# A change to a kernel

A Trainium2 kernel in raw Bass. Each change is traced through the code before it is run; then its result is given, and at the end why.

## The inputs

From the reference program:

~~~python
D_MODEL = 1024
BATCH = 1
SEQ = 128
DEPTH = 1
DEC_BATCH = 1
DEC_SEQ = 512
PAST_LEN = 256
GRID_W = 64
NA_HEADS = 8
HEAD_DIM = 64
NA_WIDTH = NA_HEADS * HEAD_DIM
WIN_ROWS = 8
WIN_COLS = 16
POOL_WINDOWS = (2, 4, 8, 16)
N_POOL_GROUPS = 4
POOL_GROUP_DIM = 128
POOL_WIDTH = N_POOL_GROUPS * POOL_GROUP_DIM
POOL_OUT_DIM = D_MODEL // N_POOL_GROUPS
N_EXPERTS = 16
CAPACITY_FACTOR = 2
D_EXPERT = 2752
N_MOD = 6
Q_BLOCK = 128
IN_WIDTH = 3 * NA_WIDTH + POOL_WIDTH + 2 * D_MODEL
EPS = 1e-6
NEG_INF = -1e30
kernel_name = "hybrid_na_pool_ecmoe_diffusion_step"
_drawn_inputs = setup_inputs
def setup_inputs(seed: int = 0) -> dict:
    key = jax.random.key(seed)
    ks = jax.random.split(key, 24)
    def nrm(k, shape, s):
        return jax.random.normal(k, shape, jnp.float32) * s
    return {
        'x_prompt': nrm(ks[0], (BATCH, SEQ, D_MODEL), 1.0),
        'x_sample': nrm(ks[1], (DEC_BATCH, DEC_SEQ, D_MODEL), 1.0),
        'cache_k': nrm(ks[2], (DEC_BATCH, DEPTH, PAST_LEN, NA_HEADS, HEAD_DIM), 1.0),
        'cache_v': nrm(ks[3], (DEC_BATCH, DEPTH, PAST_LEN, NA_HEADS, HEAD_DIM), 1.0),
        'c': nrm(ks[4], (DEC_BATCH, D_MODEL), 1.0),
        'c_ctx': nrm(ks[5], (D_MODEL,), 1.0),
        'norm1_g': 1.0 + nrm(ks[6], (DEPTH, D_MODEL), 0.02),
        'norm2_g': 1.0 + nrm(ks[7], (DEPTH, D_MODEL), 0.02),
        'w_ada': nrm(ks[8], (DEPTH, D_MODEL, N_MOD * D_MODEL), 0.5 * D_MODEL ** -0.5),
        'b_ada': nrm(ks[9], (DEPTH, N_MOD * D_MODEL), 0.02),
        'w_in': nrm(ks[10], (DEPTH, D_MODEL, IN_WIDTH), D_MODEL ** -0.5),
        'q_norm_g': 1.0 + nrm(ks[11], (DEPTH, HEAD_DIM), 0.02),
        'k_norm_g': 1.0 + nrm(ks[12], (DEPTH, HEAD_DIM), 0.02),
        'rpb': nrm(ks[13], (DEPTH, NA_HEADS, 2 * WIN_ROWS - 1, 2 * WIN_COLS - 1), 0.1),
        'w_att_proj': nrm(ks[14], (DEPTH, NA_WIDTH, D_MODEL), NA_WIDTH ** -0.5),
        'w_pool': nrm(ks[15], (DEPTH, N_POOL_GROUPS, POOL_GROUP_DIM, POOL_OUT_DIM), POOL_GROUP_DIM ** -0.5),
        'pool_scale': 1.0 + nrm(ks[16], (DEPTH, D_MODEL), 0.02),
        'w_out': nrm(ks[17], (DEPTH, D_MODEL, D_MODEL), D_MODEL ** -0.5),
        'w_router': nrm(ks[18], (DEPTH, D_MODEL, N_EXPERTS), D_MODEL ** -0.5),
        'w_gate_e': nrm(ks[19], (DEPTH, N_EXPERTS, D_MODEL, D_EXPERT), D_MODEL ** -0.5),
        'w_up_e': nrm(ks[20], (DEPTH, N_EXPERTS, D_MODEL, D_EXPERT), D_MODEL ** -0.5),
        'w_down_e': nrm(ks[21], (DEPTH, N_EXPERTS, D_EXPERT, D_MODEL), D_EXPERT ** -0.5),
    }
def setup_inputs(seed=0):
    import zlib
    import numpy as np
    out = dict(_drawn_inputs(seed))
    spreads = {}
    factors = {'cache_k': 5.817,
     'cache_v': 4.794,
     'norm1_g': 2.865,
     'norm2_g': 8.0,
     'q_norm_g': 8.0,
     'k_norm_g': 3.116,
     'rpb': 200.0,
     'pool_scale': 8.0}
    for name, (base, spread) in spreads.items():
        noise = np.random.default_rng([zlib.crc32(name.encode()), seed]).standard_normal(out[name].shape)
        drawn = base * np.exp(spread * noise) if base else spread * noise
        out[name] = __import__('jax').numpy.asarray(drawn.astype(out[name].dtype))
    for name, factor in factors.items():
        out[name] = (out[name] * factor).astype(out[name].dtype)
    return out
~~~

## The kernel

This version passes the check below. Parts that the changes do not touch are left out, as marked.

~~~python
from contextlib import ExitStack
import numpy as np
import concourse.bass as bass
from concourse import mybir
D = 1024
KD = D // 128
LAT, CTX = 512, 128
TOK = LAT + CTX
NT = TOK // 128
GRID_W, GRID_R = 64, 8
H, DH = 8, 64
PAST = 256
NE = 16
F = 2752
CAP_L, CAP_C = 2 * LAT // NE, 2 * CTX // NE
SLOTS = CAP_L + CAP_C
FC = 512
NCH = -(-F // FC)
NFB = -(-F // 128)
RING = 6
SLOT = KD * 512
PIECE = SLOT // 2
WBUF = 3
STREAM = 3
EPS = 1e-6
UNITS = 4 * H
WINDOW_BASE = (0, 8, 24, 32)
BIAS_VARIANT = (0, 1, 1, 2)
POOL_HALO = 8
ADA1 = [("ada", n) for n in range(4)]
QKV = [("in", 1), ("in", 0), ("in", 2)]
GATES = [("in", n) for n in range(3, 8)]
ADA2 = [("ada", n) for n in range(4, 12)]
TAIL = [("att", 0), ("out", 0), ("out", 1)]
CHUNKS = ADA1 + QKV + GATES + ADA2 + TAIL
C_QKV, C_GATES, C_ADA2, C_TAIL = 4, 7, 12, 20
USES = [len([i for i in range(len(CHUNKS)) if i % STREAM == s]) if s < STREAM else 0 for s in range(RING)]
def width(c):
    return min(FC, F - c * FC)
def fblocks(c):
    w = width(c)
    n = 128 if w % 128 == 0 else w // 2
    return [(f, n) for f in range(0, w, n)]
ORDER = [("gate", 0), ("up", 0)]
for _c in range(1, NCH):
    ORDER += [("gate", _c), ("up", _c), ("down", _c - 1)]
ORDER += [("down", NCH - 1)]
PIECES = []
for _j, (_kind, _c) in enumerate(ORDER):
    if _kind == "down":
        _n = len(fblocks(_c))
        PIECES += [(_j, _kind, _c, b, 2) for b in range(0, _n, 2)]
    elif width(_c) * KD <= PIECE:
        PIECES += [(_j, _kind, _c, 0, KD)]
    else:
        PIECES += [(_j, _kind, _c, b, KD // 2) for b in (0, KD // 2)]
NP = len(PIECES)
assert NP % WBUF == 0 and len(ORDER) % RING == 0
FIRST = {p[1:3]: min(i for i, q in enumerate(PIECES) if q[1:3] == p[1:3]) for p in PIECES}
LAST = {p[1:3]: max(i for i, q in enumerate(PIECES) if q[1:3] == p[1:3]) for p in PIECES}
SCATTER_AT = 2
def step_kernel(nc, a, out):
    f32, f32r, u32 = mybir.dt.float32, mybir.dt.float32r, mybir.dt.uint32
    ALU = mybir.AluOpType
    ACT = mybir.ActivationFunctionType
    AX = mybir.AxisListType.X
    ds = bass.ds
    w_ada = a["w_ada"][0].rearrange("(k p) n -> p k n", p=128)
    w_in = a["w_in"][0].rearrange("(k p) n -> p k n", p=128)
    w_att = a["w_att_proj"][0].rearrange("(k p) n -> p k n", p=128)
    w_out = a["w_out"][0].rearrange("(k p) n -> p k n", p=128)
    w_gate = a["w_gate_e"][0].rearrange("e (k p) f -> e p k f", p=128)
    w_up = a["w_up_e"][0].rearrange("e (k p) f -> e p k f", p=128)
    w_down = a["w_down_e"][0]
    xs = a["x_sample"][0].rearrange("(r j c) d -> r c j d", r=GRID_R, j=4)
    ys = out["y_sample"][0].rearrange("(r j c) d -> r c j d", r=GRID_R, j=4)
    rpb_flat = a["rpb"][0].rearrange("h r c -> (h r c)").rearrange("(a n) -> a n", a=1)
    NR = H * 15 * 31
    with ExitStack() as ctx:
        top = [-(-nc.sbuf_base // 64) * 64]
        def place(name, offset, shape, dt=f32):
            return nc.alloc_sbuf_tensor_at(name, shape, dt, offset=offset)
        def sb(name, shape, dt=f32):
            n = 4 * int(np.prod(shape[1:]))
            top[0] += -(-n // 32) * 32
            return place(name, top[0] - -(-n // 32) * 32, shape, dt)
        def sem(name):
            return ctx.enter_context(nc.semaphore(name))
        rpb_pad = nc.dram_tensor("rpb_pad", [1, NR + 32], f32, kind="Internal").ap()
        xn_rows = nc.dram_tensor("xn_rows", [TOK, D], f32, kind="Internal").ap()
        x = sb("x", [128, NT, D])
        keep = sb("keep", [128, 128])
        vecT = sb("vecT", [128, 90])
        modT = sb("modT", [128, 48, 2])
        scale1 = sb("scale1", [128, 8, 2])
        scale2 = sb("scale2", [128, 8, 2])
        small = sb("small", [128, 160])
        gates = sb("gates", [SLOTS, NE + 2])
        places = sb("places", [SLOTS, NE + 2])
        places_int = sb("places_int", [SLOTS, NE + 2], u32)
        place_now = sb("place_now", [SLOTS, 1], u32)
        shared = top[0]
        ring = place("ring", shared, [128, RING * SLOT])
        behind = shared + 4 * RING * SLOT
        mixer = place("mixer", shared, [128, RING * SLOT + 2 * WBUF * PIECE])
        w_hi = place("w_hi", behind, [128, WBUF, PIECE], f32r)
        w_lo = place("w_lo", behind + 4 * WBUF * PIECE, [128, WBUF, PIECE], f32r)
        behind += 8 * WBUF * PIECE
        misc = place("misc", behind, [128, 4640])
        hT_all = place("hT_all", behind + 4 * 4640, [128, KD, TOK])
        end_of_mixer = behind + 4 * (4640 + KD * TOK)
        top[0] = behind
        x_rows = sb("x_rows", [SLOTS, D])
        xe_hi = sb("xe_hi", [128, KD, SLOTS], f32r)
        xe_lo = sb("xe_lo", [128, KD, SLOTS], f32r)
        hid = sb("hid", [SLOTS, 2, FC])
        hT_hi = sb("hT_hi", [128, 2, 4, SLOTS], f32r)
        hT_lo = sb("hT_lo", [128, 2, 4, SLOTS], f32r)
        y_f = sb("y_f", [128, D])
        y_hi = sb("y_hi", [SLOTS, D], f32r)
        y_lo = sb("y_lo", [SLOTS, D], f32r)
        back = sb("back", [SLOTS, TOK], f32r)
        iota = sb("iota", [SLOTS, TOK])
        gate2_row = sb("gate2_row", [SLOTS, D])
        assert max(top[0], end_of_mixer) <= nc.sbuf_usable_end
        slots = [ring[:, s * SLOT:(s + 1) * SLOT] for s in range(RING)]
        stream = [mixer[:, s * SLOT:(s + 1) * SLOT] for s in range(STREAM)]
        xe_f = y_f[:, 0:KD * SLOTS].rearrange("p (k s) -> p k s", s=SLOTS)
        def at(buf, start, *shape):
            n = 1
            for s in shape:
                n *= s
            v = buf[:, start:start + n]
            if len(shape) == 2:
                return v.rearrange("p (a b) -> p a b", b=shape[1])
            if len(shape) == 3:
                return v.rearrange("p (a b c) -> p a b c", b=shape[1], c=shape[2])
            return v
# ... lines 139 to 195 left out
        ps = ctx.enter_context(nc.psum_tensor("ps", [128, 8, 512], f32))
# ... lines 197 to 228 left out
        dve_step = sem("dve_step")
        hi_ready, lo_ready, pieces_used = sem("hi_ready"), sem("lo_ready"), sem("pieces_used")
        slots_refilled, gathers_begun = sem("slots_refilled"), sem("gathers_begun")
        place_ready, gathered, xe_turned = sem("place_ready"), sem("gathered"), sem("xe_turned")
        xe_scaled, xe_mod, xe_high, xe_ready = sem("xe_scaled"), sem("xe_mod"), sem("xe_high"), sem("xe_ready")
        silu_ready, h_done, h_turned = sem("silu_ready"), sem("h_done"), sem("h_turned")
        h_high, hT_ready = sem("h_high"), sem("hT_ready")
        y_scaled, y_high, y_ready = sem("y_scaled"), sem("y_high"), sem("y_ready")
        back_ready, scattered, added = sem("back_ready"), sem("scattered"), sem("added")
        block = ctx.enter_context(nc.Block())
        def chunk_read(i):
            if i < C_QKV:
                return mod_done, i + 1
            if i < C_GATES:
                return proj_done, NT * (i - C_QKV + 1)
            if i < C_ADA2:
                return gate_done, 4 * (i - C_GATES + 1)
            if i < C_TAIL:
                return mod_done, C_QKV + i - C_ADA2 + 1
            return (branches_done, KD) if i == C_TAIL else (out_done, NT)
        def chunk_slot(i):
            return stream[i % STREAM].rearrange("p (k n) -> p k n", n=512)
        def expert_dst(j):
            kind, c = ORDER[j]
            n = D if kind == "down" else width(c)
            blocks = len(fblocks(c)) if kind == "down" else KD
            return slots[j % RING][:, 0:blocks * n].rearrange("p (b n) -> p b n", n=n)
        def load_expert(eng, e, j, free_at=None):
            kind, c = ORDER[j]
            dst = expert_dst(j)
            if free_at is not None:
                eng.wait_ge(lo_ready, free_at)
                eng.sem_inc(slots_refilled, 1)
            if kind == "down":
                n = fblocks(c)[0][1]
                dst = dst[0:n]
                src = w_down[ds(e, 1), c * FC:c * FC + width(c), :].rearrange("e (b p) n -> (e p) b n", p=n)
            else:
                w = w_gate if kind == "gate" else w_up
                src = w[ds(e, 1), :, :, c * FC:c * FC + width(c)].rearrange("e p k f -> (e p) k f")
            eng.dma_start(dst, src).then_inc(slot_loaded[j % RING], 16)
        def arrived(e, j):
            return e * (16 * (len(ORDER) // RING)) + 16 * (USES[j % RING] + j // RING + 1)
        def piece_shape(p):
            j, kind, c, b0, nb = PIECES[p]
            return (fblocks(c)[0][1], nb * D) if kind == "down" else (128, nb * width(c))
        def piece(p):
            j, kind, c, b0, nb = PIECES[p]
            return expert_dst(j)[0:piece_shape(p)[0], b0:b0 + nb, :].rearrange("p b n -> p (b n)")
        def pieces_before(j):
            return len([p for p in PIECES if p[0] < j])
        @block.sync
        def _(sp):
            for r in range(GRID_R):
                sp.dma_start(x[r:128:GRID_R, 0:4, :], xs[r]).then_inc(x_loaded, 16)
            sp.dma_start(x[:, 4, :], a["x_prompt"][0]).then_inc(x_loaded, 16)
            for i, (kind, n) in enumerate(CHUNKS):
                if i >= STREAM:
                    sp.wait_ge(*chunk_read(i - STREAM))
                s = i % STREAM
                if kind == "att":
                    sp.dma_start(stream[s].rearrange("p (k n) -> p k n", n=D), w_att).then_inc(slot_loaded[s], 16)
                else:
                    w = {"ada": w_ada, "in": w_in, "out": w_out}[kind]
                    sp.dma_start(chunk_slot(i), w[:, :, n * 512:(n + 1) * 512]).then_inc(slot_loaded[s], 16)
                if i == 2:
                    sp.dma_start(k_past, a["cache_k"][0, 0].rearrange("(t p) h d -> p t (h d)", p=128)
                                 ).then_inc(past_loaded, 16)
                    sp.dma_start(v_past, a["cache_v"][0, 0].rearrange("(t p) h d -> p t (h d)", p=128)
                                 ).then_inc(past_loaded, 16)
                if i == C_QKV + 1:
                    sp.wait_ge(pad_written, 48)
                    for r in range(GRID_R):
                        for h in range(H):
                            src = bass.AP(rpb_pad.tensor, (h * 15 + 7 - r) * 31, [[1, 16], [31, GRID_R], [1, 48]])
                            sp.dma_start(rpb_wide[r:128:GRID_R, h], src).then_inc(wide_loaded, 16)
                if i == C_GATES + 1:
                    sp.wait_ge(bias_ready, 3)
                    sp.dma_start(w_pool, a["w_pool"][0].rearrange("g p n -> p g n")).then_inc(pool_loaded, 16)
            sp.wait_ge(gate_done, 20)
            sp.dma_start(w_router, a["w_router"][0].rearrange("(k p) n -> p k n", p=128)).then_inc(router_loaded, 16)
            sp.wait_ge(merged, KD)
            for j in (2, 3, 4, 5):
                load_expert(sp, 0, j)
            sp.wait_ge(out_done, NT)
            for j in (0, 1):
                load_expert(sp, 0, j)
            sp.wait_ge(best_ready, 1)
            sp.wait_ge(rows_saved[0], 16 * 3)
            sp.wait_ge(rows_saved[1], 16 * 2)
            sp.dma_start(iota[:, :], a["const_iota"]).then_inc(iota_loaded, 16)
            J = len(ORDER)
            with sp.Fori(0, NE - 1) as e:
                for j in range(RING, J + RING):
                    free_at = e * NP + pieces_before(j - RING + 1)
                    load_expert(sp, e + j // J, j % J, free_at)
            for j in range(RING, J):
                load_expert(sp, NE - 1, j, (NE - 1) * NP + pieces_before(j - RING + 1))
            sp.wait_ge(added, 1 + (NE + 1) * 2 * NT)
            for r in range(GRID_R):
                sp.dma_start(ys[r], x[r:128:GRID_R, 0:4, :]).then_inc(stored, 16)
            sp.dma_start(out["y_prompt"][0], x[:, 4, :]).then_inc(stored, 16)
            sp.wait_ge(stored, 16 * (GRID_R + 1 + 1))
            sp.wait_ge(kstate_stored, 16)
        @block.tensor
        def _(pe):
            mm, tr = nc.tensor.matmul, nc.tensor.transpose
            def chunk_arrived(i):
                pe.wait_ge(slot_loaded[i % STREAM], 16 * (i // STREAM + 1))
# ... lines 338 to 348 left out
            def modulation(i0, i1):
                for i in range(i0, i1):
                    chunk_arrived(i)
                    w = chunk_slot(i)
                    for b in range(4):
                        n = CHUNKS[i][1] * 4 + b
                        for k in range(KD):
                            last = mm(ps[:, 6, 2 * n:2 * n + 2], w[:, k, b * 128:(b + 1) * 128], condT[:, :, k],
                                      start=(k == 0), stop=(k == KD - 1))
                    last.then_inc(mod_done, 1)
# ... lines 359 to 397 left out
            NU = UNITS + 2
# ... lines 399 to 532 left out
            def turn_gathered(e):
                pe.wait_ge(gathered, 16 * (e + 1))
                for d in range(KD):
                    last = tr(ps[:, d // 4 * 2, d % 4 * SLOTS:(d % 4 + 1) * SLOTS], x_rows[:, d * 128:(d + 1) * 128],
                              ident[0:SLOTS, 0:SLOTS])
                last.then_inc(xe_turned, 1)
            def turn_hidden(e, c):
                pe.wait_ge(h_done, e * NCH + c + 1)
                for b, (f, n) in enumerate(fblocks(c)):
                    last = tr(ps[0:n, 6, b * SLOTS:(b + 1) * SLOTS], hid[:, c % 2, f:f + n], ident[0:SLOTS, 0:SLOTS])
                last.then_inc(h_turned, 1)
            def scatter(e, i):
                pe.wait_ge(added, e * 2 * NT + i + 1)
                t, half = divmod(i, 2)
                for n, y in enumerate((y_hi, y_lo)):
                    last = mm(ps[:, 7, :], back[:, t * 128:(t + 1) * 128], y[:, half * 512:(half + 1) * 512],
                              start=(n == 0), stop=(n == 1))
                last.then_inc(scattered, 1)
            pe.wait_ge(gate2_ready, 1)
            turn_gathered(0)
            with pe.Fori(0, NE) as e:
                for p, (j, kind, c, b0, nb) in enumerate(PIECES):
                    hi, lo = w_hi[:, p % WBUF, :], w_lo[:, p % WBUF, :]
                    last_piece = p == LAST[kind, c]
                    if kind == "down":
                        if p == FIRST[kind, c]:
                            pe.wait_ge(hT_ready, e * NCH + c + 1)
                            if c == 0:
                                pe.wait_ge(y_scaled, e + 1)
                        kb = fblocks(c)[0][1]
                        first_of_all, last_of_all = c == 0 and b0 == 0, c == NCH - 1 and last_piece
                        pairs = [(hT_hi, hi), (hT_lo, hi)], [(hT_hi, lo)]
                        for part in range(2):
                            pe.wait_ge((hi_ready, lo_ready)[part], e * NP + p + 1)
                            for b in range(nb):
                                for half in range(2):
# ... lines 569 to 573 left out
                    else:
                        bank, w0 = c % 2 + (2 if kind == "up" else 0), width(c)
                        if p == FIRST[kind, c]:
                            if c < 2:
                                pe.wait_ge(xe_ready, e + 1)
                            else:
                                pe.wait_ge(h_done, e * NCH + c - 1)
                        pairs = [(xe_hi, hi), (xe_lo, hi)], [(xe_hi, lo)]
                        for part in range(2):
                            pe.wait_ge((hi_ready, lo_ready)[part], e * NP + p + 1)
                            for b in range(nb):
                                for n, (h, w) in enumerate(pairs[part]):
                                    last = mm(ps[0:SLOTS, bank, 0:w0], h[:, b0 + b, :], w[:, b * w0:(b + 1) * w0],
                                              start=(b0 + b == 0 and part == 0 and n == 0),
                                              stop=(last_piece and part == 1 and b == nb - 1))
                    last.then_inc(pieces_used, 1)
                    if 0 <= p - SCATTER_AT < 2 * NT:
                        if p == SCATTER_AT:
                            pe.wait_ge(y_ready, e + 1)
                            pe.wait_ge(back_ready, e + 1)
                        scatter(e, p - SCATTER_AT)
# ... lines 595 to 598 left out
                    if (kind, c) == ("down", NCH - 2) and last_piece:
                        turn_hidden(e, NCH - 1)
            pe.wait_ge(y_ready, NE + 1)
            pe.wait_ge(back_ready, NE + 1)
            for i in range(2 * NT):
                scatter(NE, i)
        @block.scalar
        def _(act):
            A = nc.scalar.activation
# ... lines 608 to 629 left out
            for t in range(NT):
                act.wait_ge(x_turned, t + 1)
                b = 2 * (t % 3)
                A(hT[:, :, t * 128:(t + 1) * 128].rearrange("p (a k) n -> p a k n", a=2),
                  ps[:, b:b + 2, :].rearrange("p a (k n) -> p a k n", n=128), ACT.Copy).then_inc(h_copied, 1)
            for t in range(2):
                act.wait_ge(past_turned, t + 1)
                A(kT[:, :, TOK + t * 128:TOK + (t + 1) * 128],
                  ps[:, 7 * t, :].rearrange("p (k n) -> p k n", n=128), ACT.Copy).then_inc(past_ready, 1)
            def turned_out(m):
                act.wait_ge(qk_turned, m + 1)
                dst = (kT, qT)[m // NT][:, :, m % NT * 128:(m % NT + 1) * 128]
                A(dst, ps[:, 4 + m % 2, :].rearrange("p (k n) -> p k n", n=128), ACT.Copy,
                  scale=gT[:, 0, 1 - m // NT:2 - m // NT]).then_inc(qkT_ready, 1)
            for i in range(3 * NT):
# ... lines 645 to 651 left out
                else:
                    A(v_tok[:, i - 2 * NT, :], ps[:, i % 4, :], ACT.Copy).then_inc(v_copied, 1)
                if 1 <= i <= 2 * NT:
                    turned_out(i - 1)
# ... lines 656 to 661 left out
            NU = UNITS + 2
            for u in range(NU + 1):
# ... lines 664 to 676 left out
                if u >= 1:
                    m = u - 1
                    act.wait_ge(probs_turned, m + 1)
                    if m >= 2:
                        act.wait_ge(pv_done, m - 1)
                    A(probsT[m % 2], ps[:, 3 + m % 2, :], ACT.Copy).then_inc(probsT_ready, 1)
            act.wait_ge(halo_ready, 2)
            act.wait_ge(attT_ready, 5)
            for i in range(20):
                act.wait_ge(gate_done, i + 1)
                lat, con = ps[:, i % 3, :], ps[:, 3 + i % 3, 0:CTX]
                if i < 4:
                    A(u_lat[:, i, POOL_HALO:POOL_HALO + LAT].rearrange("p (r c) -> p r c", c=GRID_W),
                      lat.rearrange("p (c r) -> p r c", r=GRID_R), ACT.Copy).then_inc(gate_copied, 1)
                    A(u_ctx[:, i, POOL_HALO:POOL_HALO + CTX], con, ACT.Copy).then_inc(gate_copied, 1)
                else:
                    g = (gaT if i < 12 else gbT)[:, (i - 4) % KD, :]
                    A(g[:, 0:LAT], lat, ACT.Sigmoid).then_inc(gate_copied, 1)
                    A(g[:, LAT:TOK], con, ACT.Sigmoid).then_inc(gate_copied, 1)
            for i in range(4):
                act.wait_ge(row_done, i + 1)
                A(gate1_row[:, i // 2, i % 2 * 512:(i % 2 + 1) * 512], ps[:, 7, :], ACT.Copy).then_inc(row_copied, 1)
            for t in range(NT):
                act.wait_ge(x2_ready, t + 1)
# ... lines 701 to 708 left out
            def high_columns(e):
                act.wait_ge(xe_mod, e + 1)
                A(xe_hi[:, :, :], xe_f, ACT.Copy).then_inc(xe_high, 1)
            def silu(e, c):
                act.wait_ge(pieces_used, WBUF + e * NP + LAST["gate", c] + 1)
                if c < 2:
                    act.wait_ge(h_turned, e * NCH + NCH)
                else:
                    act.wait_ge(h_turned, e * NCH + NCH + c - 1)
                A(hid[:, c % 2, 0:width(c)], ps[0:SLOTS, c % 2, 0:width(c)], ACT.Silu).then_inc(silu_ready, 1)
            def high_hidden(e, c):
                act.wait_ge(h_turned, e * NCH + NCH + c + 1)
                kb, nb = fblocks(c)[0][1], len(fblocks(c))
                A(hT_hi[0:kb, c % 2, 0:nb, :], ps[0:kb, 6, 0:nb * SLOTS].rearrange("p (b s) -> p b s", s=SLOTS),
                  ACT.Copy).then_inc(h_high, 1)
            high_columns(0)
            with act.Fori(0, NE) as e:
                for p, (j, kind, c, b0, nb) in enumerate(PIECES):
                    if p == FIRST[kind, c]:
                        act.wait_ge(slot_loaded[j % RING], arrived(e, j))
                    act.wait_ge(pieces_used, e * NP + p + 1)
                    rows_, n = piece_shape(p)
                    A(w_hi[0:rows_, p % WBUF, 0:n], piece(p), ACT.Copy).then_inc(hi_ready, 1)
                    for cc in range(NCH):
                        if p == min(LAST["gate", cc] + 1, NP - 1):
                            silu(e, cc)
                        if cc < NCH - 1 and p == LAST["up", cc + 1]:
                            high_hidden(e, cc)
                    if p == FIRST["down", NCH - 2] + 1:
                        high_columns(e + 1)
                high_hidden(e, NCH - 1)
                act.wait_ge(y_scaled, e + 2)
                A(y_hi[:, :], y_f[0:SLOTS, :], ACT.Copy).then_inc(y_high, 1)
        @block.vector
        def _(dve):
            V = nc.vector
            steps = [0]
            def then(ins):
                steps[0] += 1
                ins.then_inc(dve_step, 1)
                dve.wait_ge(dve_step, steps[0])
            dve.wait_ge(squared1, NT)
            V.tensor_scalar(ss1, ss1, 1.0 / D, EPS, ALU.mult, ALU.add).then_inc(ms1_ready, 1)
            dve.wait_ge(root1, 1)
            then(V.reciprocal(rs1, rs1))
            for t in range(NT):
                if t >= 2:
                    dve.wait_ge(x_turned, t - 1)
                V.tensor_scalar(xn[t % 2], x[:, t, :], rs1[:, t:t + 1], None, ALU.mult).then_inc(x_normed, 1)
                if t == 0:
                    dve.wait_ge(vec_done, 1)
                    V.tensor_copy(vecT[:, :], ps[:, 7, 0:90]).then_inc(vec_ready, 1)
                    dve.wait_ge(vec_ready, 1)
                    V.tensor_scalar(gT[:, 0, 0:1], vecT[:, 88:89], DH ** -0.5, None, ALU.mult)
                    V.tensor_copy(gT[:, 0, 1:2], vecT[:, 89:90])
                if t == 1:
                    dve.wait_ge(cond_sig, 1)
                    V.tensor_tensor(condT.rearrange("p a k -> p (a k)"), sigT, vecT[:, 0:2 * KD], ALU.mult
                                    ).then_inc(cond_ready, 1)
            b_ada = vecT[:, 40:88]
# ... lines 769 to 771 left out
            then(V.scalar_tensor_tensor(scale1[:, :, :], modT[:, 8:16, :], 1.0,
                                        vecT[:, 16:24].unsqueeze(2).broadcast_to([128, 8, 2]), ALU.add, ALU.mult))
            dve.wait_ge(h_copied, NT)
            for k in range(KD):
                V.tensor_scalar(hT[:, k, 0:LAT], hT[:, k, 0:LAT], scale1[:, k, 0:1], modT[:, k, 0:1], ALU.mult, ALU.add)
                V.tensor_scalar(hT[:, k, LAT:TOK], hT[:, k, LAT:TOK], scale1[:, k, 1:2], modT[:, k, 1:2],
                                ALU.mult, ALU.add).then_inc(h_ready, 1)
            for i in range(2 * NT):
                dve.wait_ge(qk_squared, i + 1)
                then(V.tensor_reduce(ss_qk[i % 2], squares[i % 2].rearrange("p (h d) -> p h d", d=DH), AX, ALU.add))
                V.tensor_scalar(ss_qk[i % 2], ss_qk[i % 2], 1.0 / DH, EPS, ALU.mult, ALU.add).then_inc(qk_ms, 1)
                dve.wait_ge(qk_root, i + 1)
                then(V.reciprocal(rs_qk[i % 2], rs_qk[i % 2]))
                if i >= 2:
                    dve.wait_ge(qk_turned, i - 1)
                V.tensor_tensor(normed[i % 2].rearrange("p (h d) -> p h d", d=DH),
                                ps[:, i % 4, :].rearrange("p (h d) -> p h d", d=DH),
                                rs_qk[i % 2].unsqueeze(2).broadcast_to([128, H, DH]), ALU.mult).then_inc(qk_normed, 1)
                if i == NT - 1:
                    dve.wait_ge(qk_normed, NT)
                    V.tensor_tensor(k_state, normed[i % 2].rearrange("p (h d) -> p h d", d=DH),
                                    kg_row.unsqueeze(1).broadcast_to([128, H, DH]), ALU.mult).then_inc(kstate_ready, 1)
            NU = UNITS + 2
            dve.wait_ge(bias_ready, 3)
            def finish_tile(j):
                dve.wait_ge(pv_done, min(H * (j + 1), NU))
                sums = expsum[:, j * H:(j + 1) * H]
                then(V.reciprocal(inv_sum, sums))
                if j == 0:
                    dve.wait_ge(kstate_stored, 16)
                if j >= 2:
                    dve.wait_ge(att_turned, j - 1)
                V.tensor_tensor(att[j % 2].rearrange("p (h d) -> p h d", d=DH),
                                ps[:, 5 + j % 2, :].rearrange("p (h d) -> p h d", d=DH),
                                inv_sum.unsqueeze(2).broadcast_to([128, H, DH]), ALU.mult).then_inc(att_scaled, 1)
            def copy_turned(j):
                dve.wait_ge(att_turned, j + 1)
                V.tensor_copy(attT[:, :, j * 128:(j + 1) * 128],
                              ps[:, 7, :].rearrange("p (k n) -> p k n", n=128)).then_inc(attT_ready, 1)
# ... lines 811 to 831 left out
            for g in range(4):
                dve.wait_ge(gate_copied, 2 * (g + 1))
                for u_set, L, order in ((u_lat, LAT, True), (u_ctx, CTX, False)):
# ... lines 835 to 850 left out
                    else:
                        dst, fi, ui = pooledT[:, g, LAT:TOK], f[:, c:c + L], u[:, c:c + L]
                    V.scalar_tensor_tensor(dst, fi, 1.0 / (2 << g), ui, ALU.mult, ALU.subtract).then_inc(pooled_ready, 1)
                    dve.wait_ge(pooled_ready, 2 * g + (1 if order else 2))
            dve.wait_ge(mod_done, C_QKV + len(ADA2))
            then(V.tensor_tensor(modT[:, 16:48, :], ps[:, 6, 32:96].rearrange("p (n c) -> p n c", c=2),
# ... lines 857 to 860 left out
            for i in range(4):
# ... lines 862 to 864 left out
                V.tensor_tensor(diag, ident.unsqueeze(1).broadcast_to([128, 4, 128]),
                                cols.broadcast_to([128, 4, 128]), ALU.mult).then_inc(diag_ready, 1)
            for n in range(KD):
                dve.wait_ge(branches_done, n + 1)
# ... lines 869 to 875 left out
            for t in range(NT):
# ... lines 877 to 886 left out
                if t >= 2:
                    dve.wait_ge(rows_saved[t % 2], 16 * (t // 2))
                V.tensor_scalar(xn2[t % 2], x[:, t, :], rs2[:, t:t + 1], None, ALU.mult).then_inc(xn2_ready, 1)
                dve.wait_ge(xn2_turned, t + 1)
                if t:
# ... lines 892 to 900 left out
            then(V.tensor_reduce(rmax, logits, AX, ALU.max))
            V.tensor_tensor(aff, logits, rmax.unsqueeze(2).broadcast_to([128, NT, NE]), ALU.subtract
                            ).then_inc(max2_ready, 1)
            dve.wait_ge(exp2_ready, 1)
            then(V.tensor_reduce(rsum, aff, AX, ALU.add))
            then(V.reciprocal(rsum, rsum))
            V.tensor_tensor(aff, aff, rsum.unsqueeze(2).broadcast_to([128, NT, NE]), ALU.mult
                            ).then_inc(aff_ready, 1)
            dve.wait_ge(aff_turned, 1)
# ... lines 910 to 912 left out
            for o, m, s0, cap in ((0, LAT, 0, CAP_L), (LAT, CTX, CAP_L, CAP_C)):
                src, dst = affN[:, o:o + m], left[:, o:o + m]
                for n in range(s0, s0 + cap, 8):
                    then(V.max(best[:, n:n + 8], src))
                    V.max_index(found[:, n:n + 8], best[:, n:n + 8], src)
                    then(V.match_replace(dst, best[:, n:n + 8], src, -1.0))
                    src = dst
            lat = found[:, 0:CAP_L]
            then(V.tensor_scalar(found_col[:, 0:CAP_L], lat, GRID_W - 1, 3, ALU.bitwise_and, ALU.logical_shift_left))
            then(V.tensor_scalar(lat, lat, 6, None, ALU.logical_shift_right))
            then(V.tensor_tensor(lat, lat, found_col[:, 0:CAP_L], ALU.bitwise_or))
            then(V.tensor_copy(best_place, found))
            V.tensor_scalar(best_place[:, CAP_L:SLOTS], best_place[:, CAP_L:SLOTS], float(LAT), None, ALU.add
                            ).then_inc(best_ready, 1)
            for i in range(4):
                if i:
                    dve.wait_ge(row_done, 4 + i)
                cols = modT[:, 40 + i // 2 * 4:44 + i // 2 * 4, i % 2:i % 2 + 1]
                V.tensor_tensor(diag, ident.unsqueeze(1).broadcast_to([128, 4, 128]),
                                cols.broadcast_to([128, 4, 128]), ALU.mult).then_inc(diag_ready, 1)
                if i == 0:
                    dve.wait_ge(best_turned, 1)
                    V.memset(gates[:, NE:NE + 2], 0.0)
                    V.memset(places[:, NE:NE + 2], 0.0)
                    V.tensor_copy(gates[:, 0:NE], ps[0:SLOTS, 5, 0:NE])
                    then(V.tensor_copy(places[:, 0:NE], ps[0:SLOTS, 5, NE:2 * NE]))
                    then(V.tensor_copy(places_int[:, :], places[:, :]))
                    V.tensor_copy(place_now[:, :], places_int[:, 0:1]).then_inc(place_ready, 1)
            dve.wait_ge(row_done, 8)
            dve.wait_ge(rows_saved[0], 16 * 3)
            dve.wait_ge(rows_saved[1], 16 * 2)
            V.tensor_copy(gate2_row[:, :].rearrange("p (a n) -> p a n", a=2), ps[0:SLOTS, 0:2, :]
                          ).then_inc(gate2_ready, 1)
            V.memset(y_hi[:, :].bitcast(f32), 0.0)
            V.memset(y_lo[:, :].bitcast(f32), 0.0).then_inc(y_ready, 1)
            V.memset(back[:, :].bitcast(f32), 0.0).then_inc(back_ready, 1)
            dve.sem_inc(y_scaled, 1)
            dve.sem_inc(added, 1)
            dve.sem_inc(pieces_used, WBUF)
            dve.sem_inc(h_turned, NCH)
            def fit_columns(e):
                dve.wait_ge(xe_turned, e + 1)
                X = ps[:, 0:3:2, 0:4 * SLOTS].rearrange("p a (k s) -> p a k s", s=SLOTS)
                xe4 = xe_f.rearrange("p (a k) s -> p a k s", a=2)
                for s, (o, m) in enumerate(((0, CAP_L), (CAP_L, CAP_C))):
                    last = V.tensor_tensor(xe4[:, :, :, o:o + m], X[:, :, :, o:o + m],
                                           scale2[:, :, s:s + 1].rearrange("p (a k) o -> p a k o", a=2)
                                           .broadcast_to([128, 2, 4, m]), ALU.mult)
                last.then_inc(xe_scaled, 1)
                dve.wait_ge(xe_scaled, e + 1)
                for s, (o, m) in enumerate(((0, CAP_L), (CAP_L, CAP_C))):
                    last = V.tensor_tensor(xe_f[:, :, o:o + m], xe_f[:, :, o:o + m],
                                           modT[:, 24:32, s:s + 1].broadcast_to([128, 8, m]), ALU.add)
                last.then_inc(xe_mod, 1)
            def low_columns(e):
                dve.wait_ge(xe_high, e + 1)
                V.tensor_tensor(xe_lo[:, :, :], xe_f, xe_hi[:, :, :].bitcast(f32), ALU.subtract).then_inc(xe_ready, 1)
            def hidden(e, c):
                dve.wait_ge(pieces_used, WBUF + e * NP + LAST["up", c] + 1)
                dve.wait_ge(silu_ready, e * NCH + c + 1)
                h = hid[:, c % 2, 0:width(c)]
                V.tensor_tensor(h, h, ps[0:SLOTS, 2 + c % 2, 0:width(c)], ALU.mult).then_inc(h_done, 1)
            def low_hidden(e, c):
                dve.wait_ge(h_high, e * NCH + c + 1)
                kb, nb = fblocks(c)[0][1], len(fblocks(c))
                V.tensor_tensor(hT_lo[0:kb, c % 2, 0:nb, :],
                                ps[0:kb, 6, 0:nb * SLOTS].rearrange("p (b s) -> p b s", s=SLOTS),
                                hT_hi[0:kb, c % 2, 0:nb, :].bitcast(f32), ALU.subtract).then_inc(hT_ready, 1)
            def add_back(e, i):
                dve.wait_ge(scattered, e * 2 * NT + i + 1)
                t, half = divmod(i, 2)
                xt = x[:, t, half * 512:(half + 1) * 512]
                V.tensor_tensor(xt, xt, ps[:, 7, :], ALU.add).then_inc(added, 1)
            fit_columns(0)
            low_columns(0)
            dve.wait_ge(gathered, 16)
            V.tensor_copy(place_now[:, :], places_int[:, 1:2]).then_inc(place_ready, 1)
            dve.wait_ge(iota_loaded, 16)
            with dve.Fori(0, NE) as e:
                for p, (j, kind, c, b0, nb) in enumerate(PIECES):
                    rows_, n = piece_shape(p)
                    dve.wait_ge(hi_ready, e * NP + p + 1)
                    V.tensor_tensor(w_lo[0:rows_, p % WBUF, 0:n], piece(p), w_hi[0:rows_, p % WBUF, 0:n].bitcast(f32),
                                    ALU.subtract).then_inc(lo_ready, 1)
                    if 0 <= p - SCATTER_AT - 1 < 2 * NT:
                        add_back(e, p - SCATTER_AT - 1)
                    for cc in range(NCH):
                        if p == LAST["up", cc] + 1:
                            hidden(e, cc)
                        if cc < NCH - 1 and p == LAST["up", cc + 1]:
                            low_hidden(e, cc)
                    if p == SCATTER_AT + 2 * NT + 2:
                        V.tensor_scalar(back[:, :], iota[:, :], places[:, ds(e, 1)], None, ALU.is_equal
                                        ).then_inc(back_ready, 1)
                        dve.wait_ge(gathered, 16 * (e + 2))
                        V.tensor_copy(place_now[:, :], places_int[:, ds(e + 2, 1)]).then_inc(place_ready, 1)
                    if p == FIRST["down", NCH - 2]:
                        fit_columns(e + 1)
                    if p == FIRST["down", NCH - 2] + 1:
                        low_columns(e + 1)
                low_hidden(e, NCH - 1)
                dve.wait_ge(pieces_used, WBUF + (e + 1) * NP)
                V.scalar_tensor_tensor(y_f[0:SLOTS, :].rearrange("p (a n) -> p a n", a=2), ps[0:SLOTS, 4:6, :],
                                       gates[:, ds(e, 1)], gate2_row[:, :].rearrange("p (a n) -> p a n", a=2),
                                       ALU.mult, ALU.mult).then_inc(y_scaled, 1)
                dve.wait_ge(y_high, e + 1)
                V.tensor_tensor(y_lo[:, :], y_f[0:SLOTS, :], y_hi[:, :].bitcast(f32), ALU.subtract
                                ).then_inc(y_ready, 1)
            for i in range(2 * NT):
                add_back(NE, i)
        @block.gpsimd
        def _(pool):
            pool.wait_ge(wide_loaded, 16 * GRID_R * H)
            pool.wait_ge(consts_loaded, 48)
            for v in range(3):
                for h in range(H):
                    last = nc.gpsimd.tensor_tensor(
                        bias[:, v * H + h], rpb_wide[:, h, :, 8 * v:32 + 8 * v][:, :, ::-1].rearrange("p r c -> p c r"),
                        mask[:, v, :].unsqueeze(2).broadcast_to([128, 32, GRID_R]), ALU.add)
                last.then_inc(bias_ready, 1)
            pool.wait_ge(rows_saved[0], 16 * 3)
            pool.wait_ge(rows_saved[1], 16 * 2)
            def gather(e):
                pool.wait_ge(place_ready, e + 1)
                pool.sem_inc(gathers_begun, 1)
                nc.gpsimd.indirect_dma_start(
                    out=x_rows[:, :], out_offset=None, in_=xn_rows,
                    in_offset=bass.IndirectOffsetOnAxis(ap=place_now[:, 0:1], axis=0)).then_inc(gathered, 16)
            gather(0)
            with pool.Fori(0, NE) as e:
                pool.wait_ge(xe_turned, e + 1)
                gather(e + 1)
def _constants():
# ... lines 1046 to 1053 left out
    for g in range(4):
        w = 2 << g
        for i in range(8):
            fix[g, 0, i] = w / (i + w - w // 2 - max(i - w // 2, 0))
            fix[g, 1, i] = w / (min(i - 8 + w - w // 2, 0) - (i - 8 - w // 2))
    mixer[:, 96:160] = fix.reshape(1, 64)
    mixer[:, 160:288] = 1.0
    mixer[:, 288:288 + CAP_L] = 1.0
    mixer[:, 288 + SLOTS + CAP_L:288 + 2 * SLOTS] = 1.0
    iota = np.tile(np.arange(TOK, dtype=np.float32), (SLOTS, 1))
    return {"const_keep": keep, "const_mixer": mixer, "const_iota": iota}
_OUTS = {"y_prompt": (1, CTX, D), "y_sample": (1, LAT, D), "state_k": (CTX, H * DH), "state_v": (CTX, H * DH)}
def kernel(**inputs):
# ... lines 1067 to 1071 left out
    for name, v in {**inputs, **_constants()}.items():
        v = np.ascontiguousarray(v)
        arrays[f"in_{name}"] = v
        a[name] = nc.dram_tensor(f"in_{name}", v.shape, mybir.dt.from_np(v.dtype), kind="ExternalInput").ap()
    for name, shape in _OUTS.items():
        out[name] = nc.dram_tensor(f"out_{name}", shape, mybir.dt.float32, kind="ExternalOutput").ap()
# ... lines 1078 to 1082 left out
~~~

## The check

Each version is built for the chip and then run in the instruction-level simulator with its race detector on. The run must end, and the outputs must be finite and agree with the reference within bounds. A version can fail by a data race, a semaphore race, a deadlock, NaN or inf, wrong values, a read of memory that it has not written, or a refusal by the build. The simulator fills memory that was never written with NaN and refuses most reads of bytes that still belong to an earlier tile.

## Change 1, to the kernel above

~~~diff
--- before.py
+++ after.py
@@ -35,8 +35,10 @@
 CHUNKS = ADA1 + QKV + GATES + ADA2 + TAIL
 C_QKV, C_GATES, C_ADA2, C_TAIL = 4, 7, 12, 20
 USES = [len([i for i in range(len(CHUNKS)) if i % STREAM == s]) if s < STREAM else 0 for s in range(RING)]
+def start(c):
+    return 0 if c == 0 else F - (NCH - c) * FC
 def width(c):
-    return min(FC, F - c * FC)
+    return start(c + 1) - start(c) if c + 1 < NCH else FC
 def fblocks(c):
     w = width(c)
     n = 128 if w % 128 == 0 else w // 2
@@ -58,7 +60,8 @@
 assert NP % WBUF == 0 and len(ORDER) % RING == 0
 FIRST = {p[1:3]: min(i for i, q in enumerate(PIECES) if q[1:3] == p[1:3]) for p in PIECES}
 LAST = {p[1:3]: max(i for i, q in enumerate(PIECES) if q[1:3] == p[1:3]) for p in PIECES}
-SCATTER_AT = 2
+SCALE_AT = 1
+SCATTER_AT = 4
 def step_kernel(nc, a, out):
     f32, f32r, u32 = mybir.dt.float32, mybir.dt.float32r, mybir.dt.uint32
     ALU = mybir.AluOpType
@@ -95,7 +98,7 @@
         scale1 = sb("scale1", [128, 8, 2])
         scale2 = sb("scale2", [128, 8, 2])
         small = sb("small", [128, 160])
-        gates = sb("gates", [SLOTS, NE + 2])
+        gates = sb("gates", [SLOTS, NE + 1])
         places = sb("places", [SLOTS, NE + 2])
         places_int = sb("places_int", [SLOTS, NE + 2], u32)
         place_now = sb("place_now", [SLOTS, 1], u32)
@@ -262,10 +265,10 @@
             if kind == "down":
                 n = fblocks(c)[0][1]
                 dst = dst[0:n]
-                src = w_down[ds(e, 1), c * FC:c * FC + width(c), :].rearrange("e (b p) n -> (e p) b n", p=n)
+                src = w_down[ds(e, 1), start(c):start(c) + width(c), :].rearrange("e (b p) n -> (e p) b n", p=n)
             else:
                 w = w_gate if kind == "gate" else w_up
-                src = w[ds(e, 1), :, :, c * FC:c * FC + width(c)].rearrange("e p k f -> (e p) k f")
+                src = w[ds(e, 1), :, :, start(c):start(c) + width(c)].rearrange("e p k f -> (e p) k f")
             eng.dma_start(dst, src).then_inc(slot_loaded[j % RING], 16)
         def arrived(e, j):
             return e * (16 * (len(ORDER) // RING)) + 16 * (USES[j % RING] + j // RING + 1)
@@ -721,6 +724,10 @@
                 kb, nb = fblocks(c)[0][1], len(fblocks(c))
                 A(hT_hi[0:kb, c % 2, 0:nb, :], ps[0:kb, 6, 0:nb * SLOTS].rearrange("p (b s) -> p b s", s=SLOTS),
                   ACT.Copy).then_inc(h_high, 1)
+            def high_rows(e):
+                act.wait_ge(y_scaled, e + 1)
+                act.wait_ge(scattered, 2 * NT * (e + 1))
+                A(y_hi[:, :], y_f[0:SLOTS, :], ACT.Copy).then_inc(y_high, 1)
             high_columns(0)
             with act.Fori(0, NE) as e:
                 for p, (j, kind, c, b0, nb) in enumerate(PIECES):
@@ -734,11 +741,12 @@
                             silu(e, cc)
                         if cc < NCH - 1 and p == LAST["up", cc + 1]:
                             high_hidden(e, cc)
+                    if p == SCALE_AT + 1:
+                        high_rows(e)
                     if p == FIRST["down", NCH - 2] + 1:
                         high_columns(e + 1)
                 high_hidden(e, NCH - 1)
-                act.wait_ge(y_scaled, e + 2)
-                A(y_hi[:, :], y_f[0:SLOTS, :], ACT.Copy).then_inc(y_high, 1)
+            high_rows(NE)
         @block.vector
         def _(dve):
             V = nc.vector
@@ -932,9 +940,9 @@
                                 cols.broadcast_to([128, 4, 128]), ALU.mult).then_inc(diag_ready, 1)
                 if i == 0:
                     dve.wait_ge(best_turned, 1)
-                    V.memset(gates[:, NE:NE + 2], 0.0)
+                    V.memset(gates[:, 0:1], 0.0)
                     V.memset(places[:, NE:NE + 2], 0.0)
-                    V.tensor_copy(gates[:, 0:NE], ps[0:SLOTS, 5, 0:NE])
+                    V.tensor_copy(gates[:, 1:NE + 1], ps[0:SLOTS, 5, 0:NE])
                     then(V.tensor_copy(places[:, 0:NE], ps[0:SLOTS, 5, NE:2 * NE]))
                     then(V.tensor_copy(places_int[:, :], places[:, :]))
                     V.tensor_copy(place_now[:, :], places_int[:, 0:1]).then_inc(place_ready, 1)
@@ -943,12 +951,10 @@
             dve.wait_ge(rows_saved[1], 16 * 2)
             V.tensor_copy(gate2_row[:, :].rearrange("p (a n) -> p a n", a=2), ps[0:SLOTS, 0:2, :]
                           ).then_inc(gate2_ready, 1)
-            V.memset(y_hi[:, :].bitcast(f32), 0.0)
-            V.memset(y_lo[:, :].bitcast(f32), 0.0).then_inc(y_ready, 1)
+            V.memset(ps[0:SLOTS, 4:6, :], 0.0).then_inc(pieces_used, WBUF)
             V.memset(back[:, :].bitcast(f32), 0.0).then_inc(back_ready, 1)
-            dve.sem_inc(y_scaled, 1)
+            dve.sem_inc(scattered, 2 * NT)
             dve.sem_inc(added, 1)
-            dve.sem_inc(pieces_used, WBUF)
             dve.sem_inc(h_turned, NCH)
             def fit_columns(e):
                 dve.wait_ge(xe_turned, e + 1)
@@ -978,8 +984,18 @@
                 V.tensor_tensor(hT_lo[0:kb, c % 2, 0:nb, :],
                                 ps[0:kb, 6, 0:nb * SLOTS].rearrange("p (b s) -> p b s", s=SLOTS),
                                 hT_hi[0:kb, c % 2, 0:nb, :].bitcast(f32), ALU.subtract).then_inc(hT_ready, 1)
+            def scale_rows(e):
+                dve.wait_ge(pieces_used, WBUF + e * NP)
+                dve.wait_ge(xe_ready, e + 1)
+                V.scalar_tensor_tensor(y_f[0:SLOTS, :].rearrange("p (a n) -> p a n", a=2), ps[0:SLOTS, 4:6, :],
+                                       gates[:, ds(e, 1)], gate2_row[:, :].rearrange("p (a n) -> p a n", a=2),
+                                       ALU.mult, ALU.mult).then_inc(y_scaled, 1)
+            def low_rows(e):
+                dve.wait_ge(y_high, e + 1)
+                V.tensor_tensor(y_lo[:, :], y_f[0:SLOTS, :], y_hi[:, :].bitcast(f32), ALU.subtract
+                                ).then_inc(y_ready, 1)
             def add_back(e, i):
-                dve.wait_ge(scattered, e * 2 * NT + i + 1)
+                dve.wait_ge(scattered, 2 * NT + e * 2 * NT + i + 1)
                 t, half = divmod(i, 2)
                 xt = x[:, t, half * 512:(half + 1) * 512]
                 V.tensor_tensor(xt, xt, ps[:, 7, :], ALU.add).then_inc(added, 1)
@@ -994,6 +1010,10 @@
                     dve.wait_ge(hi_ready, e * NP + p + 1)
                     V.tensor_tensor(w_lo[0:rows_, p % WBUF, 0:n], piece(p), w_hi[0:rows_, p % WBUF, 0:n].bitcast(f32),
                                     ALU.subtract).then_inc(lo_ready, 1)
+                    if p == SCALE_AT:
+                        scale_rows(e)
+                    if p == SCALE_AT + 1:
+                        low_rows(e)
                     if 0 <= p - SCATTER_AT - 1 < 2 * NT:
                         add_back(e, p - SCATTER_AT - 1)
                     for cc in range(NCH):
@@ -1011,13 +1031,8 @@
                     if p == FIRST["down", NCH - 2] + 1:
                         low_columns(e + 1)
                 low_hidden(e, NCH - 1)
-                dve.wait_ge(pieces_used, WBUF + (e + 1) * NP)
-                V.scalar_tensor_tensor(y_f[0:SLOTS, :].rearrange("p (a n) -> p a n", a=2), ps[0:SLOTS, 4:6, :],
-                                       gates[:, ds(e, 1)], gate2_row[:, :].rearrange("p (a n) -> p a n", a=2),
-                                       ALU.mult, ALU.mult).then_inc(y_scaled, 1)
-                dve.wait_ge(y_high, e + 1)
-                V.tensor_tensor(y_lo[:, :], y_f[0:SLOTS, :], y_hi[:, :].bitcast(f32), ALU.subtract
-                                ).then_inc(y_ready, 1)
+            scale_rows(NE)
+            low_rows(NE)
             for i in range(2 * NT):
                 add_back(NE, i)
         @block.gpsimd
~~~

### Trace

1. The hunks in order.
 - `start(c)`/`width(c)`: chunk bounds, so `PIECES`, `FIRST`, `LAST`.
 - `SCALE_AT = 1`, `SCATTER_AT = 4`: positions of the scatter, `add_back` and `back` writes.
 - `gates` loses one column.
 - `load_expert` sources use `start(c)`.
 - ACT: `high_rows`, called at p == 2 and once after the loop; semaphores `y_scaled`, `scattered`, `y_high`.
 - DVE setup: `gates` column 0 zeroed, experts in 1..16; `y_hi`/`y_lo` memsets gone; memset of PSUM banks 4-5 carrying `then_inc(pieces_used, WBUF)`; `scattered` seeded with 10; no seed of `y_scaled`, and none of `y_ready` either.
 - DVE: `scale_rows`, `low_rows` at p == 1, 2 and after the loop; `add_back` waits 10 higher.

2. Shapes. NCH is 6. `start` gives 0, 192, 704, 1216, 1728, 2240, and widths are 192 then 512 five times, 2240 + 512 = 2752. All F columns are covered once. `start(NCH)` is never called, because of `c + 1 < NCH`. `fblocks(0)` is (0,96),(96,96); the rest have four blocks of 128.

3. Pieces. gate0 0; up0 1; gate1 2-3; up1 4-5; down0 6; gate2 7-8; up2 9-10; down1 11-12; gate3 13-14; up3 15-16; down2 17-18; gate4 19-20; up4 21-22; down3 23-24; gate5 25-26; up5 27-28; down4 29-30; down5 31-32. NP = 33, divisible by 3, and ORDER has 18 jobs, divisible by 6, so both asserts hold. The largest piece is 2048 = `PIECE`; down0 is (96, 2048). `arrived` depends on e and j alone and is unchanged. `free_at` for j = 23 is e*33 + `pieces_before(18)` = 33 more, so a slot is refilled only after its last lo split.

4. DMA of down0: rows 0..191 as `(b p)` with p = 96, into `dst[0:96]`, shape [96, 2, 1024] on both sides. Reads by `piece(p)` stop at 96 rows. Lines 569 to 573 (the down matmuls) are not shown; `kb` is computed just above them and hT is written for the same 96 rows.

5. Does the name `start` collide? `at(buf, start, *shape)` shadows it only inside `at`, and `start=` in `mm` is a keyword. `load_expert` resolves to the module function in the printed code.

6. Counts of the moved stage. `scale_rows` runs for e = 0..16, so `y_scaled` reaches 17. PE waits `y_scaled` e + 1 before down0 (piece 6) in trip e; that value now means banks 4-5 of expert e-1 were read at DVE p == 1 of the same trip. `y_high` and `y_ready` also reach 17; the tail waits `y_ready` NE + 1 = 17. In trip 5: y_f takes expert 4's sum, `gates[:, 5]` holds expert 4, and `back` was written in trip 4 from `places[:, 4]`. All three agree. Tail: `gates[:, 16]` is expert 15, inside 17 columns.

7. `scattered`: seed 10, trip e brings it to 20 + 10e. `add_back(e, i)` waits 10 + 10e + i + 1. `high_rows(e)` waits 10(e+1), that is all scatters of trip e-1; for e = 16 it waits 170 = 10 + 160. So y_hi is overwritten only after PE finished reading, and y_lo follows via `y_high`. `added` ends at 1 + 170, the value SP waits for.

8. Could a PE increment of `scattered` or `pieces_used` meet a seeded wait? The first PE scatter needs `y_ready` 1, which DVE issues after `dve.sem_inc(scattered, 2 * NT)`. The first PE piece needs `hi_ready` 1, and ACT's first conversion waits `pieces_used` 1, which only the memset can give. Both seeds are ordered first.

9. The increment of 3 on a compute instruction: the Trainium skill (Key Constraints) says compute semaphores increment by 1, where every other compute `then_inc` printed uses 1. This could be a build refusal; the same kind of amount was a sequencer `sem_inc` before. The skill's wording contrasts the usual compute step with DMA's required 16, and does not describe a refusal of larger compute amounts. It stays as a residual risk.

10. The memset of `ps[0:SLOTS, 4:6, :]`: VectorE may write 4-byte values to PSUM. PE's earlier use of bank 5 precedes `best_turned`, DVE's own reads of it precede the memset, and `row_done` 8 is waited before it. PE then sits at `gate2_ready` and `turn_gathered(0)`, banks 0 and 2. `scale_rows(0)` waits `pieces_used` 3, which fires at memset completion, and an engine-attached update is a completion signal by the skill's PSUM page. The result is 0 * 0 * `gate2_row`, and `back` is 0 in trip 0, so nothing is added. The skill says VectorE writes leave has_written alone; down0 has `first_of_all` for its start, so the zeros do not matter there.

11. y_f aliases `xe_f` (640 columns). `scale_rows(e)` overwrites it at p == 1. The readers of `xe_f` for expert e after `fit_columns(e)` are `high_columns(e)` and `low_columns(e)`; `wait_ge(xe_ready, e + 1)` closes both, as `low_columns` waited for `xe_high`. The next writer, `fit_columns(e+1)` at p == 29, comes after `low_rows` at p == 2, which waited `y_high`; `low_rows`' own read of y_f is closed by its `y_ready`, which PE waits for before the scatters that `add_back` waits for. For e = 16 `xe_ready` is 1 + 16 = 17, so the tail passes.

12. Is xe_hi overwritten while up5 (piece 28) reads it? ACT's own wait at p == 30 only covers piece 27. But `high_columns(e+1)` waits `xe_mod`, from `fit_columns` at DVE p == 29, and `hidden(e, 5)` runs first in that iteration with a wait for piece 28. Ordered.

13. Deadlock, first pieces of a trip. ACT p=1: split, then `silu(e, 0)` waits piece 0, which needs only lo(0). DVE p=1: lo(1), `scale_rows`, waiting on old pieces and `xe_ready`. ACT p=2: split, `high_rows`. DVE p=2: lo(2), `low_rows`, `hidden(e, 0)`. PE scatter 0 after piece 4 needs `y_ready`, already issued at p=2. Scatter 1 after piece 5 needs `add_back(0)` at DVE p=5, placed before `low_hidden(0)`. Piece 6 needs `hT_ready` from p=5. In the middle, scatter i follows piece 4+i and its predecessor's add sits at DVE p=4+i after lo(4+i). No cycle. Lines 595 to 598 are not shown; turning after either gate1 or up1 works with these positions.

14. End of trip: DVE no longer waits for all pieces. down5 needs `hT_ready` from `low_hidden(e, 5)`, still before the next trip. w_lo reuse is held through `hi_ready`, which follows `pieces_used` of piece p-3. The banks used before `scale_rows` finishes are 0-3, 6 and 7 only, so no bank is shared with 4-5.

15. `back` is now rewritten at p == 16; the last `add_back` of the trip is p == 14, after scatter 9. The gather wait there needs `place_ready` e + 2, given in trip e-1 or before the loop. Hid buffers: `silu(e, 0)` and `silu(e, 1)` wait all six turns of the previous trip.

16. First writes: y_hi, with no memset, is first written by `high_rows(0)` and y_lo by `low_rows(0)`, both before `y_ready` 1. `gates` column 0 is zeroed before use.

17. Weighing: the riskiest new access is `scale_rows` writing y_f over `xe_f`, closed by `dve.wait_ge(xe_ready, e + 1)`. The remaining doubts are the increment of 3 and the unseen PE lines. The forecast is a pass.

Verdict before the run: it passes the check (chance of passing: 86 in 100).

### Result

The version passed the check.

## Why change 1 passed

A near version failed with a data race:

~~~text
RaceCondition: Single-core race (core 0)
WRITE(y_f_72) without proper synchronization with prior op READ(y_f_72) which is DVE instruction #338, but this WRITE is only synchronized with DVE instructions through #337.
Prior Instruction I-4299 : DVE TensorTensor wait:S[xe_high]>=1 out=[dt.float32r@xe_lo_68_set:[[640, 128], [1, 640]]] in=[dt.float32@y_f_72_set:[[1024, 128], [1, 640]], dt.float32@xe_hi_67_set:[[640, 128], [1, 640]]] op=AluOpType.subtract  update:S[xe_ready]++1
[cut]
~~~

From that version to this one:

~~~diff
--- before.py
+++ after.py
@@ -987,4 +987,5 @@
             def scale_rows(e):
                 dve.wait_ge(pieces_used, WBUF + e * NP)
+                dve.wait_ge(xe_ready, e + 1)
                 V.scalar_tensor_tensor(y_f[0:SLOTS, :].rearrange("p (a n) -> p a n", a=2), ps[0:SLOTS, 4:6, :],
                                        gates[:, ds(e, 1)], gate2_row[:, :].rearrange("p (a n) -> p a n", a=2),
~~~

The easiest place to break is `y_f`, whose first 640 columns are `xe_f`. `low_columns(0)` reads them just before the loop, and in trip 0 `scale_rows(0)` writes `y_f` a few DVE instructions later. The rule comes from the message: the write must be synchronised with the earlier read, even on the same engine.

Without the added line, `wait_ge(pieces_used, WBUF)` is met by the memset, which is issued before `low_columns(0)`. `hi_ready` leads back through `high_columns(0)` only to the `xe_mod` instruction. This likely explains "only synchronized with DVE instructions through #337". The message names the reader #338: it waits `xe_high` 1 and increments `xe_ready`. `dve.wait_ge(xe_ready, e + 1)` waits for exactly that reader.

From trip 1 on, `pieces_used` at `WBUF + e * NP` already implies PE's last `lo_ready` wait of the previous trip. That DVE split (p = 32) comes after `low_columns(e)` (p = 30). The old kernel wrote `y_f` only after `wait_ge(pieces_used, WBUF + (e + 1) * NP)`, so the same chain covered its reader even in trip 0. The early `scale_rows(0)` lost that cover.

The trace in hindsight. The forecast was right. Step 11 decided it: it found the alias and the `xe_ready` wait, though not that only trip 0 needs it.

Step 14 is false in "0-3, 6 and 7": `scatter` in a trip waits `y_ready` e + 1, which follows `scale_rows(e)`, so bank 7 is not used by that trip before the scaling ends. Banks 3 and 6 do not belong in the list either: piece 4 follows piece 2, whose `lo_ready` comes from a split issued after `scale_rows(e)`, and `turn_hidden(e, 0)` waits for `h_done` from DVE p == 2. The trip's own matmuls reach only banks 0-2 by then, so the conclusion stands.

Steps 4, 13 and 14 rested partly on left-out lines, and step 10 gave no closing line for bank 4's earlier use. The pass settles these, and step 9's increment of 3, for the build and simulator only; on a chip they are not run.

To carry over. When a loop's tail stage moves to the head of the next trip, check its first trip separately: a seeded semaphore wait may no longer order its write after same-engine reads of an aliased buffer issued before the loop.
